# A change to a kernel

A Trainium2 kernel in Tile. Each change is traced through the code before it is run; then its result is given, and at the end why.

## The inputs

From the reference program:

~~~python
D_MODEL = 1024
BATCH = 1
SEQ = 1024
DEPTH = 2
N_MIXERS = 4
GRID_W = 64
EPS = 1e-6
D_FF = 4 * D_MODEL
ROPE_THETA = 10000.0
NA_HEADS = 16
NA_HEAD_DIM = D_MODEL // NA_HEADS
NA_WIN_ROWS = 8
NA_WIN_COLS = 16
NA_Q_ROWS = 2
NA_COL_BLOCK = NA_WIN_COLS
NA_COL_BAND = 2 * NA_WIN_COLS
GDN_HEADS = 8
GDN_DK = D_MODEL // GDN_HEADS
GDN_DV = D_MODEL // GDN_HEADS
GDN_CONV = 5
GDN_CHUNK = 64
MLA_HEADS = 16
MLA_Q_RANK = 3 * D_MODEL // 4
MLA_KV_RANK = D_MODEL // 4
MLA_NOPE = 64
MLA_ROPE = 32
MLA_V = 64
MLA_Q_BLOCK = 128
RET_HEADS = 8
RET_DK = D_MODEL // RET_HEADS
RET_DV = 2 * D_MODEL // RET_HEADS
RET_CHUNK = 128
kernel_name = 'hybrid_bidir_na_gdn_mla_retention'
~~~

The reference program's inputs, by name, type and shape:

~~~text
x: float32 [1, 1024, 1024]
na_norm: float32 [1, 1024]
na_w_qkv: float32 [1, 1024, 3072]
na_rpb: float32 [1, 16, 15, 31]
na_w_o: float32 [1, 1024, 1024]
gdn_norm: float32 [1, 1024]
gdn_w_in: float32 [1, 1024, 4128]
gdn_conv: float32 [1, 3072, 5]
gdn_a_log_f: float32 [1, 8]
gdn_a_log_b: float32 [1, 8]
gdn_dt_bias_f: float32 [1, 8]
gdn_dt_bias_b: float32 [1, 8]
gdn_o_norm: float32 [1, 128]
gdn_w_o: float32 [1, 1024, 1024]
mla_norm: float32 [0, 1024]
mla_w_in: float32 [0, 1024, 1056]
mla_q_norm: float32 [0, 768]
mla_w_uq: float32 [0, 768, 1536]
mla_kv_norm: float32 [0, 256]
mla_w_ukv: float32 [0, 256, 2048]
mla_w_o: float32 [0, 1024, 1024]
ret_norm: float32 [0, 1024]
ret_w_in: float32 [0, 1024, 6144]
ret_gn: float32 [0, 2048]
ret_w_o: float32 [0, 2048, 1024]
mlp_norm: float32 [2, 1024]
mlp_w1: float32 [2, 1024, 4096]
mlp_w2: float32 [2, 4096, 1024]
final_norm: float32 [1024]
~~~

## The kernel

This version passes the check below. Parts that the changes do not touch are left out, as marked.

~~~python
from collections import deque
from contextlib import ExitStack, contextmanager
import concourse.bass as bass
import concourse.tile as tile
from concourse import mybir
from concourse._compat import with_exitstack
FP32 = mybir.dt.float32
F32R = mybir.dt.float32r
AF = mybir.ActivationFunctionType
ALU = mybir.AluOpType
PSUM = bass.MemoryType.PSUM
DRAM = bass.MemoryType.DRAM
P = 128
S = 1024
D = 1024
ND = D // P
NT = S // P
HALF = 512
EPS = 1e-6
class Trunk:
    def __init__(self, ctx, tc, h):
        self.ctx, self.tc, self.nc, self.in_ = ctx, tc, tc.nc, h
        pool = lambda name, **k: ctx.enter_context(tc.tile_pool(name=name, bufs=1, **k))
        self.const = pool("const")
        self.sb = pool("sb")
        self.ps = pool("ps", space=PSUM)
        self.dram = pool("dram", space=DRAM)
        self.wk = self.pw = None
        nc = tc.nc
        c = self.const
        self.ident = c.tile([P, P], FP32, name="ident")
        nc.sync.dma_start(out=self.ident, in_=h["ident"])
        self.ones = c.tile([P, P], FP32, name="ones")
        nc.vector.memset(self.ones, 1.0)
        self.mhalf = c.tile([P, 1], FP32, name="mhalf")
        nc.vector.memset(self.mhalf, -0.5)
        self.phalf = c.tile([P, 1], FP32, name="phalf")
        nc.vector.memset(self.phalf, 0.5)
        self.n = 0
    @contextmanager
    def phase(self, name):
        with self.tc.tile_pool(name=name, bufs=1, reuse_waits="tile") as wk, \
                self.tc.tile_pool(name=name + "_ps", bufs=1, space=PSUM, reuse_waits="tile") as pw:
            self.wk, self.pw = wk, pw
            yield
    def work(self, tag, shape=None, bufs=1, dt=FP32):
        return self.wk.tile(shape or [P, S], dt, tag=tag, name=self.uid(tag), bufs=bufs)
    def bank(self, tag, shape, bufs):
        return self.pw.tile(shape, FP32, tag=tag, name=self.uid(tag), bufs=bufs)
    def uid(self, s):
        self.n += 1
        return f"{s}_{self.n}"
    def big(self, tag, name=None, bufs=1, dt=FP32, shape=None):
        return self.sb.tile(shape or [P, S], dt, tag=tag, name=self.uid(name or tag), bufs=bufs)
    def half(self, tag, bufs=2):
        return (self.wk if tag == "acc" else self.sb).tile([P, HALF], FP32, tag=tag, name=self.uid(tag), bufs=bufs)
    def gain(self, src, tag):
        t = self.const.tile([P, ND], FP32, name=tag)
        self.nc.sync.dma_start(out=t, in_=src.rearrange("(a p) -> p a", p=P))
        return t
    def weight(self, src):
        nc = self.nc
        out = []
        for r0 in range(0, src.shape[0], HALF):
            nk = min(HALF, src.shape[0] - r0) // P
            raw = self.wraw()
            nc.sync.dma_start(out=raw[:, :nk], in_=src[r0:r0 + nk * P].rearrange("(a p) c -> p a c", p=P))
            out += self.split_w(raw, nk)
        return out
    def wraw(self):
        return self.sb.tile([P, 4, P], FP32, tag="wraw", name=self.uid("wraw"), bufs=3)
    def split_w(self, raw, nk=4):
        nc = self.nc
        hi = self.sb.tile([P, 4, P], F32R, tag="whi", name=self.uid("whi"), bufs=3)
        lo = self.sb.tile([P, 4, P], F32R, tag="wlo", name=self.uid("wlo"), bufs=3)
        nc.scalar.copy(out=hi[:, :nk], in_=raw[:, :nk])
        nc.vector.tensor_tensor(out=lo[:, :nk], in0=raw[:, :nk], in1=hi[:, :nk].bitcast(FP32), op=ALU.subtract)
        return [(hi[:, k], lo[:, k]) for k in range(nk)]
    def job(self, w, xs, evac):
        nc = self.nc
        for half in range(2):
            sl = slice(half * HALF, (half + 1) * HALF)
            ps = self.ps.tile([P, HALF], FP32, tag="mm", name=self.uid("mm"), bufs=2)
            n, last = 0, 3 * len(w) - 1
            for (whi, wlo), (xhi, xlo) in zip(w, xs):
                for a, b in ((whi, xhi), (whi, xlo), (wlo, xhi)):
                    nc.tensor.matmul(out=ps, lhsT=a, rhs=b[:, sl], start=n == 0, stop=n == last)
                    n += 1
            evac(half, sl, ps)
    def norm_tile(self, d, gain, st):
        nc = self.nc
        h = self.h[d]
        hi = self.big(f"xhi{d}", dt=F32R)
        lo = self.big(f"xlo{d}", dt=F32R)
        nc.scalar.activation(out=hi, in_=h, func=AF.Copy, scale=gain[:, d:d + 1])
        nc.vector.scalar_tensor_tensor(out=lo, in0=h, scalar=gain[:, d:d + 1], in1=hi.bitcast(FP32),
                                       op0=ALU.mult, op1=ALU.subtract)
        st["x"].append((hi, lo))
        self.sumsq(d, st)
    def sumsq(self, d, st):
# ... lines 101 to 103 left out
        for half in range(2):
            hv = self.h[d][:, half * HALF:(half + 1) * HALF]
            acc = st["acc"][half]
            if d == 0:
                nc.scalar.activation(out=acc, in_=hv, func=AF.Square)
            else:
                sq = self.half("r2")
                nc.scalar.activation(out=sq, in_=hv, func=AF.Square)
                nc.gpsimd.tensor_tensor(out=acc, in0=acc, in1=sq, op=ALU.add)
    def rstd_cols(self, acc):
        nc = self.nc
        ps = self.ps.tile([P, NT], FP32, tag="mm", name=self.uid("mm"), bufs=2)
        for t in range(NT):
            nc.tensor.matmul(out=ps[:, t:t + 1], lhsT=acc[t // 4][:, (t % 4) * P:(t % 4 + 1) * P], rhs=self.ones[:, 0:1],
                             start=True, stop=True)
        r = self.sb.tile([P, NT], FP32, tag="rcol", name=self.uid("rcol"), bufs=2)
        nc.vector.tensor_scalar(out=r, in0=ps, scalar1=1.0 / D, scalar2=EPS, op0=ALU.mult, op1=ALU.add)
        nc.gpsimd.tensor_tensor(out=r, in0=r, in1=self.mhalf.broadcast_to([P, NT]), op=ALU.pow)
        return r
    def norm_end(self, st):
        nc = self.nc
        st["rcol"] = r = self.rstd_cols(st["acc"])
        st["rstd"] = rstd = self.big("rstd")
        for half in range(2):
            ps = self.ps.tile([P, HALF], FP32, tag="mm", name=self.uid("mm"), bufs=2)
            for j in range(4):
                t = half * 4 + j
                nc.tensor.matmul(out=ps[:, j * P:(j + 1) * P], lhsT=r[:, t:t + 1].broadcast_to([P, P]),
                                 rhs=self.ident, start=True, stop=True)
            nc.scalar.copy(out=rstd[:, half * HALF:(half + 1) * HALF], in_=ps)
        return st
    def load_x(self, gain):
# ... lines 136 to 142 left out
        st = {"x": []}
        for d in range(ND):
            h = self.work(f"h{d}")
            for half in range(2):
                ps = self.ps.tile([P, HALF], FP32, tag="mm", name=self.uid("mm"), bufs=2)
# ... lines 148 to 154 left out
        return self.norm_end(st)
    def mlp(self, st, w1, w2, after, reorder=False):
        nc = self.nc
        x, rstd = st["x"], st["rstd"]
        nblk = w1.shape[1] // D
        for b in range(nblk):
            a = []
            for f in range(ND):
                c0 = b * D + f * P
                ahi = self.work(f"ahi{f}", dt=F32R)
                alo = self.work(f"alo{f}", dt=F32R)
                def evac(half, sl, ps):
                    r = self.half("r")
                    q = self.half("r2")
                    nc.vector.scalar_tensor_tensor(out=r, in0=ps, scalar=0.0, in1=rstd[:, sl], op0=ALU.max, op1=ALU.mult)
                    nc.scalar.activation(out=ahi[:, sl], in_=r, func=AF.Square)
                    nc.gpsimd.tensor_tensor(out=q, in0=r, in1=r, op=ALU.mult)
                    nc.vector.tensor_tensor(out=alo[:, sl], in0=q, in1=ahi[:, sl].bitcast(FP32), op=ALU.subtract)
                self.job(self.weight(w1[:, c0:c0 + P]), x, evac)
                a.append((ahi, alo))
            for d in range(ND):
                moved = reorder and b == nblk - 1
                hn = self.big("rstd", name="hseq") if moved else self.h[d]
                def evac(half, sl, ps):
                    h = self.h[d]
                    if moved:
                        v = lambda a: a.rearrange("p (t r c) -> p t r c", r=16, c=8)
                        out = hn.rearrange("p (r t c) -> p t r c", r=16, c=8)[:, 4 * half:4 * half + 4]
                        for t in range(4):
                            nc.vector.tensor_tensor(out=out[:, t], in0=v(ps)[:, t], in1=v(h[:, sl])[:, t], op=ALU.add)
                    else:
                        nc.vector.tensor_tensor(out=h[:, sl], in0=ps, in1=h[:, sl], op=ALU.add)
# ... lines 187 to 196 left out
        for half in range(2):
# ... lines 198 to 208 left out
    def final_end(self, st):
        nc = self.nc
        r = self.rstd_cols(st["acc"])
        for t in range(NT):
            nat = st["nat"][t]
            if t % 2:
                nc.scalar.activation(out=nat, in_=nat, func=AF.Copy, scale=r[:, t:t + 1])
            else:
                nc.vector.tensor_scalar(out=nat, in0=nat, scalar1=r[:, t:t + 1], scalar2=None, op0=ALU.mult)
            nc.sync.dma_start(out=self.out[t * P:(t + 1) * P, :], in_=nat)
    NEG = -1.0e30
    def na_bias_table(self, rpb):
        nc = self.nc
        tab = self.dram.tile([16, 8, 15, 56], FP32, name="natab")
# ... lines 223 to 233 left out
    def na(self, st, wqkv, rpb):
# ... lines 235 to 238 left out
        for cg in range(2):
# ... lines 240 to 249 left out
            for t in range(NT):
                tk = slice(t * P, (t + 1) * P)
                ps = self.ps.tile([P, HALF], FP32, tag="mm", name=self.uid("mm"), bufs=2)
# ... lines 253 to 265 left out
        def load_bias(n):
            for hh in range(2):
                for r in range(16):
                    r0 = min(max(r - 4, 0), 8)
                    d0 = 7 + r0 - r
                    nc.sync.dma_start(out=bias[n % 2 * 2 + hh][r * 8:r * 8 + 8, r0:r0 + 8, :], in_=tab[2 * n + hh, :, d0:d0 + 8, :])
        load_bias(0)
        o = []
        for n in range(8):
            q, k = self.work(f"qk{n % 2 * 2}"), self.work(f"qk{n % 2 * 2 + 1}")
            def evac_q(half, sl, ps):
                nc.vector.scalar_tensor_tensor(out=q[:, sl], in0=ps, scalar=0.125, in1=rstd[:, sl], op0=ALU.mult, op1=ALU.mult)
            def evac_k(half, sl, ps):
                nc.vector.tensor_tensor(out=k[:, sl], in0=ps, in1=rstd[:, sl], op=ALU.mult)
# ... lines 280 to 285 left out
            for t4 in range(2):
                ops = self.bank("o", [P, HALF], 2)
                for t in range(4 * t4, 4 * t4 + 4):
# ... lines 289 to 293 left out
                    for hh in range(2):
# ... lines 295 to 313 left out
                        if hh == 0:
                            nc.scalar.copy(out=pt, in_=tps[:, :w])
                        else:
                            nc.vector.tensor_copy(out=pt, in_=tps[:, :w])
                        pts.append(pt)
                    for j in range(nb):
                        for hh in range(2):
                            c = (2 * n + hh) * 64
                            nc.tensor.matmul(out=ops[64 * hh:64 * hh + 64, (t % 4) * P:(t % 4 + 1) * P],
                                             lhsT=v[b0 + j][:, c:c + 64], rhs=pts[hh][:, j * P:(j + 1) * P],
                                             start=j == 0, stop=j == nb - 1)
                nc.scalar.copy(out=on[:, t4 * HALF:(t4 + 1) * HALF], in_=ops)
        y = []
        for n in range(8):
            hi, lo = self.big(f"xhi{n}", dt=F32R), self.big(f"xlo{n}", dt=F32R)
            nc.scalar.copy(out=hi, in_=o[n])
            nc.vector.tensor_tensor(out=lo, in0=o[n], in1=hi.bitcast(FP32), op=ALU.subtract)
            y.append((hi, lo))
        return y
    def out_proj(self, y, wo, after):
        nc = self.nc
        for d in range(ND):
            def evac(half, sl, ps):
                h = self.h[d]
                nc.vector.tensor_tensor(out=h[:, sl], in0=ps, in1=h[:, sl], op=ALU.add)
            self.job(self.weight(wo[:, d * P:(d + 1) * P]), y, evac)
            after(d)
    def spill(self, d):
        if d == 0:
            self.hs = self.dram.tile([ND, P, S], FP32, tag="hs", name=self.uid("hs"), bufs=1)
        self.nc.sync.dma_start(out=self.hs[d], in_=self.h[d])
    def unspill(self):
        self.h = []
        for d in range(ND):
            h = self.work(f"h{d}")
            self.nc.sync.dma_start(out=h, in_=self.hs[d])
            self.h.append(h)
    def gdn_consts(self):
        nc = self.nc
        self.masks = []
        for i in range(4):
            m = self.wk.tile([P, P], F32R, tag=f"mask{i}", name=self.uid("mask"), bufs=1)
            raw = self.half("r")[:, :P]
            nc.sync.dma_start(out=raw, in_=self.in_["masks"][i])
            nc.scalar.copy(out=m, in_=raw)
            self.masks.append(m)
    def gdn_gates(self, st, w, a_log, dt):
        nc = self.nc
# ... lines 362 to 368 left out
        rstd = st["rstd"]
        def evac(half, sl, ps):
            nc.vector.tensor_tensor(out=bgt[0:32, sl], in0=ps[0:32], in1=rstd[0:32, sl], op=ALU.mult)
        self.job(wt, st["x"], evac)
        nps = self.bank("pa", [P, 8, 2, 2, 8], 2)
        for b in range(8):
# ... lines 375 to 385 left out
        for d in range(2):
            nc.scalar.activation(out=beta[:, d], in_=nps[:, :, 0, d], func=AF.Tanh, scale=0.5)
            nc.vector.tensor_tensor(out=x[:, d], in0=nps[:, :, 1, d], in1=row[:, 0, d].unsqueeze(1).broadcast_to([P, 8, 8]), op=ALU.add)
        nc.vector.tensor_scalar(out=beta, in0=beta, scalar1=1.0, scalar2=0.5, op0=ALU.add, op1=ALU.mult)
        nc.vector.scalar_tensor_tensor(out=e, in0=x, scalar=-1.0, in1=x, op0=ALU.mult, op1=ALU.min)
        nc.scalar.activation(out=e, in_=e, func=AF.Exp)
        nc.vector.tensor_scalar(out=u, in0=e, scalar1=1.0, scalar2=None, op0=ALU.add)
        nc.scalar.activation(out=g, in_=u, func=AF.Ln)
        nc.vector.scalar_tensor_tensor(out=u, in0=u, scalar=-1.0, in1=e, op0=ALU.add, op1=ALU.subtract)
        nc.vector.tensor_tensor(out=g, in0=g, in1=u, op=ALU.subtract)
        nc.vector.scalar_tensor_tensor(out=g, in0=x, scalar=0.0, in1=g, op0=ALU.max, op1=ALU.add)
        for d in range(2):
            nc.vector.scalar_tensor_tensor(out=g[:, d], in0=g[:, d], scalar=-1.0,
                                           in1=row[:, 1, d].unsqueeze(1).broadcast_to([P, 8, 8]), op0=ALU.mult, op1=ALU.mult)
        self.ghi = self.wk.tile(sh, F32R, tag="ghi", name=self.uid("ghi"), bufs=1)
        self.glo = self.work("glo", sh)
        nc.scalar.copy(out=self.ghi, in_=g)
        nc.vector.tensor_tensor(out=self.glo, in0=g, in1=self.ghi.bitcast(FP32), op=ALU.subtract)
        le, ge, gt, lt = [m.bitcast(FP32) for m in self.masks]
        self.eG, self.eK, self.eL = [self.work(t, sh) for t in ("eG", "eK", "eL")]
        for dst, ms in ((self.eG, (le, ge)), (self.eK, (gt, lt)), (self.eL, (self.ones, self.ones))):
            ps = self.bank("pa", sh, 2)
            for d in range(2):
                nc.tensor.matmul(out=ps[:, d], lhsT=ms[d], rhs=g[:, d], start=True, stop=True)
            nc.scalar.activation(out=dst, in_=ps, func=AF.Exp)
    def conv_job(self, jobs, st, w, cw, out):
        nc, rstd = self.nc, st["rstd"]
        xp = self.xps[self.nxp % 2]
        self.nxp += 1
        dst = []
        def evac(half, sl, ps):
            nc.vector.tensor_tensor(out=xp[:, 2 + half * HALF:2 + (half + 1) * HALF], in0=ps, in1=rstd[:, sl], op=ALU.mult)
        def first():
            dst.append(out())
            nc.scalar.activation(out=dst[0], in_=xp[:, 0:S], func=AF.Copy, scale=cw[:, 0:1])
        def tap(t):
            nc.vector.scalar_tensor_tensor(out=dst[0], in0=xp[:, t:t + S], scalar=cw[:, t:t + 1], in1=dst[0], op0=ALU.mult, op1=ALU.add)
        def last():
            nc.scalar.activation(out=dst[0], in_=dst[0], func=AF.Silu)
        jobs.add(w, st["x"], evac, [first] + [lambda t=t: tap(t) for t in range(1, 5)] + [last])
    def qk_jobs(self, jobs, h, hd, st, w, cw):
        def out(i):
            if "qk" not in hd:
                hd["qk"] = self.work("qk", [P, 2, S], 3)
            return hd["qk"][:, i]
        for i, c0 in ((0, D), (1, 0)):
            self.conv_job(jobs, st, w[:, c0 + h * P:c0 + (h + 1) * P], cw[:, c0 // P + h], lambda i=i: out(i))
    def vz_jobs(self, jobs, h, hd, st, w, cw):
        nc, rstd = self.nc, st["rstd"]
        def vt():
            hd["vt"] = self.work("vt")
            return hd["vt"]
        self.conv_job(jobs, st, w[:, 2 * D + h * P:2 * D + (h + 1) * P], cw[:, 16 + h], vt)
        def evac(half, sl, ps):
            if half == 0:
                hd["z"] = self.work("z", bufs=2)
            nc.vector.tensor_tensor(out=hd["z"][:, sl], in0=ps, in1=rstd[:, sl], op=ALU.mult)
        jobs.add(w[:, 3 * D + h * P:3 * D + (h + 1) * P], st["x"], evac,
                 [lambda: nc.scalar.activation(out=hd["z"], in_=hd["z"], func=AF.Silu)])
    def gdn_prep(self, h, hd):
        nc = self.nc
        qk = hd["qk"]
        le, ge, gt, lt = self.masks
        nps = self.bank("pa", [P, 2, 8], 2)
        for i in range(2):
            sqs = []
            for half in range(2):
                sq = self.half("r2")
                nc.scalar.activation(out=sq, in_=qk[:, i, half * HALF:(half + 1) * HALF], func=AF.Square)
                sqs.append(sq)
            yield
            for b in range(8):
                nc.tensor.matmul(out=nps[:, i, b:b + 1], lhsT=sqs[b // 4][:, (b % 4) * P:(b % 4 + 1) * P],
                                 rhs=self.ones[:, 0:1], start=True, stop=True)
        E = self.work("E", [P, 2, 8, P], 2)
        rhs = {}
        def product(i):
            d, bs = i % 2, slice(i // 2 * 4, i // 2 * 4 + 4)
            m = ((le, ge)[d]).bitcast(FP32).unsqueeze(1).broadcast_to([P, 4, P])
            for tag, gg in (("r", self.ghi.bitcast(FP32)), ("r2", self.glo)):
                t = self.sb.tile([P, 4, P], F32R, tag=tag, name=self.uid(tag), bufs=2)
                nc.gpsimd.tensor_tensor(out=t, in0=m, in1=gg[:, d, bs, h:h + 1].broadcast_to([P, 4, P]), op=ALU.mult)
                rhs[i, tag] = t
        product(0)
        nrm, s, vsc = self.work("nrm", [P, 2, 8], 2), self.work("s", [P, 2, 8], 2), self.work("vsc", [P, 8], 2)
        rc = self.work("nq", [P, 8])
        nc.vector.tensor_scalar(out=nrm, in0=nps, scalar1=EPS, scalar2=None, op0=ALU.add)
        nc.vector.reciprocal(out=rc, in_=nrm[:, 0])
        nc.vector.tensor_tensor(out=s, in0=self.beta[:, :, :, h], in1=rc.unsqueeze(1).broadcast_to([P, 2, 8]), op=ALU.mult)
        product(1)
        yield
        yield
        L = self.work("L", [P, 2, 8, P])
        hd.update(nrm=nrm, s=s, vsc=vsc, L=L, A=E)
        def products(b2):
            ps = self.bank("pa", [P, 2, 2, P], 2)
            for j in range(2):
                sl = slice((2 * b2 + j) * P, (2 * b2 + j + 1) * P)
                nc.tensor.matmul(out=ps[:, j], lhsT=qk[:, 0, sl], rhs=qk[:, :, sl], start=True, stop=True)
            return ps
        def scale(b2, ps):
            for d in range(2):
                for j in range(2):
                    b = 2 * b2 + j
                    nc.vector.scalar_tensor_tensor(out=L[:, d, b], in0=ps[:, j, 0], scalar=s[:, d, b:b + 1], in1=E[:, d, b],
                                                   op0=ALU.mult, op1=ALU.mult)
                bs = slice(2 * b2, 2 * b2 + 2)
                nc.vector.tensor_tensor(out=E[:, d, bs], in0=ps[:, :, 1], in1=E[:, d, bs], op=ALU.mult)
        for i in range(4):
            d, bs = i % 2, slice(i // 2 * 4, i // 2 * 4 + 4)
            ps = self.bank("pa", [P, 4, P], 2)
            for j, tag in enumerate(("r", "r2")):
                nc.tensor.matmul(out=ps, lhsT=(gt, lt)[d], rhs=rhs[i, tag], start=j == 0, stop=j == 1)
            if i < 2:
                product(i + 2)
            yield
            nc.scalar.activation(out=E[:, d, bs], in_=ps, func=AF.Exp)
            sg = 1 if d == 0 else -1
            nc.gpsimd.affine_select(out=E[:, d, bs], in_=E[:, d, bs], pattern=[[0, 4], [sg, P]], compare_op=ALU.is_ge,
                                    fill=0.0, base=0, channel_multiplier=-sg)
            yield
            if i % 2:
                for b2 in (i - 1, i):
                    ps = products(b2)
                    yield
                    scale(b2, ps)
                    yield
        ld = self.work("ld", [P, 8, 32])
        dsc = self.dram.tile([2, 8, 4, 32, 32], FP32, tag="dsc", name=self.uid("dsc"), bufs=2)
        for k in range(4):
            r = slice(32 * k, 32 * k + 32)
            nc.vector.transpose(out=ld[r], in_=L[r, 0, :, r])
            nc.sync.dma_start(out=dsc[1, :, k].rearrange("b j i -> j b i"), in_=L[r, 1, :, r])
        nc.sync.dma_start(out=dsc[0].rearrange("b s j i -> (s j) b i"), in_=ld)
        lp = self.work("lp", [P, 32, 32])
        for par in range(2):
            nc.sync.dma_start(out=lp[64 * par:64 * par + 64], in_=dsc.rearrange("d b s j i -> (d b s) j i"))
        xi = self.work("xi", [P, 32, 16])
        tmp = self.work("xt", [P, 136])
# ... lines 525 to 535 left out
        dsr = self.dram.tile([2, 2, 8, 4, 32, 16], FP32, tag="dsr", name=self.uid("dsr"), bufs=2)
        nc.sync.dma_start(out=dsr.rearrange("e d b s j i -> (e d b s) j i"), in_=xi)
        hd["dsr"] = dsr
        yield
    def gdn_levels(self, hd):
        nc = self.nc
        L, Y, X, dsr = hd["L"], self.Y, self.X, hd["dsr"]
        xd, yd = self.work("xd", [P, 2, 8, 32]), self.work("yd", [P, 2, 8, 32])
        xr = self.work("lp", [P, 2, 8, 2, 16])
        for d in range(2):
            for par in range(2):
                nc.sync.dma_start(out=xr[:, d, :, par], in_=dsr[par, d].rearrange("b s j i -> (s j) b i"))
        nc.scalar.copy(out=xd[:, 0].rearrange("p b (m e) -> p b m e", e=2), in_=xr[:, 0].rearrange("p b e m -> p b m e"))
        nc.scalar.copy(out=yd[:, 1].rearrange("p b (m e) -> p b m e", e=2), in_=xr[:, 1].rearrange("p b e m -> p b m e"))
        nc.vector.transpose(out=yd[:, 0].rearrange("p b i -> p (b i)"), in_=xd[:, 0].rearrange("p b i -> p (b i)"))
        nc.vector.transpose(out=xd[:, 1].rearrange("p b i -> p (b i)"), in_=yd[:, 1].rearrange("p b i -> p (b i)"))
        yield
        R = [slice(32 * k, 32 * k + 32) for k in range(4)]
        pairs = ((0, 0, 1), (0, 2, 3), (1, 1, 0), (1, 3, 2))
        pp = self.bank("pa", [P, 8, 32], 2)
        for b in range(8):
            for d, a, z in pairs:
                nc.tensor.matmul(out=pp[R[z], b], lhsT=L[R[a], d, b, R[z]], rhs=xd[R[a], d, b], start=True, stop=True)
            if b % 4 == 3:
                yield
        p1 = self.work("ld", [P, 8, 32])
        nc.vector.tensor_copy(out=p1, in_=pp)
        for k in range(4):
            nc.scalar.copy(out=Y[R[k], :, :, R[k]], in_=yd[R[k], :, :, :])
            d, o = k // 2, k % 2
            nc.vector.tensor_copy(out=X[R[k], :, 32 * o:32 * o + 32], in_=xd[R[k], d])
        yield
        yp = self.bank("pa", [P, 8, 32], 2)
        xps = self.bank("pa", [P, 8, 32], 2)
        for b in range(8):
            for d, z in ((0, 1), (1, 2)):
                nc.tensor.matmul(out=xps[R[z], b], lhsT=yd[R[z], d, b], rhs=p1[R[z], b], start=True, stop=True)
        nc.vector.tensor_scalar(out=X[R[1], :, 0:32], in0=xps[R[1]], scalar1=-1.0, scalar2=None, op0=ALU.mult)
        nc.vector.tensor_scalar(out=X[R[2], :, 32:64], in0=xps[R[2]], scalar1=-1.0, scalar2=None, op0=ALU.mult)
        for b in range(8):
            for d, a, z in pairs:
                nc.tensor.matmul(out=yp[R[a], b], lhsT=p1[R[z], b], rhs=yd[R[z], d, b], start=True, stop=True)
        yield
        for d, a, z in pairs:
            nc.scalar.mul(out=Y[R[a], d, :, R[z]], in_=yp[R[a]], mul=-1.0)
        H = (slice(0, 64), slice(64, 128))
        pp = self.bank("pa", [P, 8, 64], 2)
        for b in range(8):
            for d in range(2):
                a, z = H[d], H[1 - d]
                nc.tensor.matmul(out=pp[z, b], lhsT=L[a, d, b, z], rhs=X[a, b], start=True, stop=True)
        yield
        p2 = self.half("r").rearrange("p (b c) -> p b c", c=64)
        nc.vector.tensor_copy(out=p2, in_=pp)
        yield
        yp = self.bank("pa", [P, 8, 64], 2)
        for b in range(8):
            for d in range(2):
                a, z = H[d], H[1 - d]
                nc.tensor.matmul(out=yp[a, b], lhsT=p2[z, b], rhs=Y[z, d, b, z], start=True, stop=True)
        yield
        for d in range(2):
            nc.scalar.mul(out=Y[H[d], d, :, H[1 - d]], in_=yp[H[d]], mul=-1.0)
    def gdn_scan(self, h, hd, onorm):
        nc = self.nc
        qk, s, A, vt = hd["qk"], hd["s"], hd["A"], hd["vt"]
        kn, vs = self.work("kn", [P, 8, P]), self.work("vs", [P, 8, P])
        for half in range(2):
            hs = slice(half * 4, half * 4 + 4)
            for src in (qk[:, 0], vt):
                ps = self.bank("pa", [P, 4, P], 2)
                for j in range(4):
                    b = half * 4 + j
                    nc.tensor.transpose(out=ps[:, j], in_=src[:, b * P:(b + 1) * P], identity=self.ident)
                yield
                if src is vt:
                    nc.vector.tensor_tensor(out=vs[:, hs], in0=ps, in1=hd["vsc"][:, hs].unsqueeze(2).broadcast_to([P, 4, P]), op=ALU.mult)
                else:
                    nc.scalar.copy(out=kn[:, hs], in_=ps)
        o = self.work("o", [P, 8, P])
        neG = self.work("neG", [P, 2, 8])
        nc.vector.tensor_scalar(out=neG, in0=self.eG[:, :, :, h], scalar1=-1.0, scalar2=None, op0=ALU.mult)
        state = [None, None]
        late = []
        def outputs():
            banks = []
            for t, d, b, vn, S_ in late:
                oo = self.bank("oo", [P, 2, P], 2)
                banks.append(oo)
                nc.tensor.matmul(out=oo[:, 0], lhsT=A[:, d, b], rhs=vn, start=True, stop=True)
                if S_ is not None:
                    nc.tensor.matmul(out=oo[:, 1], lhsT=qk[:, 1, b * P:(b + 1) * P], rhs=S_, start=True, stop=True)
            for oo, (t, d, b, vn, S_) in zip(banks, late):
                yield
                if t < 4:
                    nc.scalar.copy(out=o[:, b], in_=oo[:, 0])
                else:
                    nc.vector.tensor_tensor(out=o[:, b], in0=oo[:, 0], in1=o[:, b], op=ALU.add)
                if S_ is not None:
                    nc.vector.scalar_tensor_tensor(out=o[:, b], in0=oo[:, 1], scalar=self.eG[:, d, b, h:h + 1], in1=o[:, b], op0=ALU.mult, op1=ALU.add)
            late.clear()
        for t in range(8):
            bl = (t, 7 - t)
            ch = [self.bank("ch", [P, 4, P], 2) for _ in range(2)]
            kd, r, vn = [None] * 2, [None] * 2, [None] * 2
            for d in range(2):
                if t:
                    nc.tensor.matmul(out=ch[d][:, 0], lhsT=qk[:, 0, bl[d] * P:(bl[d] + 1) * P], rhs=state[d], start=True, stop=True)
            if t < 7:
                for d in range(2):
                    kd[d] = self.work("kd", [P, P], 2)
                    nc.scalar.activation(out=kd[d], in_=kn[:, bl[d]], func=AF.Copy, scale=self.eK[:, d, bl[d], h:h + 1])
            for d in range(2):
                r[d] = vs[:, bl[d]]
                if t:
                    r[d] = self.work("rr", [P, P], 2)
                    nc.vector.scalar_tensor_tensor(out=r[d], in0=ch[d][:, 0], scalar=neG[:, d, bl[d]:bl[d] + 1], in1=vs[:, bl[d]], op0=ALU.mult, op1=ALU.add)
            out = outputs() if late else iter(())
            next(out, None)
            yield
            for d in range(2):
                nc.tensor.matmul(out=ch[d][:, 1], lhsT=self.Y[:, d, bl[d]], rhs=r[d], start=True, stop=True)
            for d in range(2):
                vn[d] = self.work("vn", [P, P], 2)
                if d:
                    nc.scalar.activation(out=vn[d], in_=ch[d][:, 1], func=AF.Copy, scale=s[:, d, bl[d]:bl[d] + 1])
                else:
                    nc.vector.tensor_scalar(out=vn[d], in0=ch[d][:, 1], scalar1=s[:, d, bl[d]:bl[d] + 1], scalar2=None, op0=ALU.mult)
            next(out, None)
            yield
            old = list(state)
            if t < 7:
                for d in range(2):
                    nc.tensor.matmul(out=ch[d][:, 2], lhsT=kd[d], rhs=vn[d], start=True, stop=True)
                for d in range(2):
                    Sn = self.work(f"S{d}", [P, P], 2)
                    if old[d] is None:
                        nc.scalar.copy(out=Sn, in_=ch[d][:, 2])
                    else:
                        nc.vector.scalar_tensor_tensor(out=Sn, in0=old[d], scalar=self.eL[:, d, bl[d], h:h + 1], in1=ch[d][:, 2], op0=ALU.mult, op1=ALU.add)
                    state[d] = Sn
            for _ in out:
                pass
            yield
            late += [(t, d, bl[d], vn[d], old[d]) for d in range(2)]
        yield from outputs()
        ss, nq = self.work("ss", [P, 8]), self.work("nq", [P, 8])
        for b in range(8):
            jk = self.work("rr", [P, P], 2)
            nc.scalar.activation(out=jk, in_=o[:, b], func=AF.Square, accum_out=ss[:, b:b + 1])
            if b % 2:
                yield
        nc.vector.tensor_scalar(out=nq, in0=hd["nrm"][:, 1], scalar1=P * EPS, scalar2=None, op0=ALU.mult)
        nc.vector.scalar_tensor_tensor(out=ss, in0=ss, scalar=1.0 / P, in1=nq, op0=ALU.mult, op1=ALU.add)
        nc.gpsimd.tensor_tensor(out=ss, in0=ss, in1=self.mhalf.broadcast_to([P, 8]), op=ALU.pow)
        yield
        yield
        nc.vector.tensor_tensor(out=o, in0=o, in1=ss.unsqueeze(2).broadcast_to([P, 8, P]), op=ALU.mult)
        yield
        z = hd["z"]
        for half in range(2):
            ps = self.bank("pa", [P, 4, P], 2)
            for j in range(4):
                nc.tensor.transpose(out=ps[:, j], in_=o[:, half * 4 + j], identity=self.ident)
            yield
            sl = slice(half * HALF, (half + 1) * HALF)
            nc.vector.scalar_tensor_tensor(out=z[:, sl], in0=ps.rearrange("p a b -> p (a b)"), scalar=onorm, in1=z[:, sl], op0=ALU.mult, op1=ALU.mult)
        nc.sync.dma_start(out=self.ys[h], in_=z)
    def gdn(self, st, w, conv, a_log, dt, onorm, wo):
        with self.tc.manual_schedule(engines=ENGINES):
            return self.gdn_body(st, w, conv, a_log, dt, onorm, wo)
    def gdn_body(self, st, w, conv, a_log, dt, onorm, wo):
        nc = self.nc
        cw = self.work("cw", [P, 24, 5])
        nc.sync.dma_start(out=cw, in_=conv.rearrange("(a p) t -> p a t", p=P))
        on = self.work("on", [P, 1])
        nc.sync.dma_start(out=on, in_=onorm.unsqueeze(1))
        self.gdn_consts()
        self.xps = [self.work(f"xp{i}", [P, S + 4]) for i in range(2)]
        self.nxp = 0
        for xp in self.xps:
            nc.vector.memset(xp[:, 0:2], 0.0)
            nc.vector.memset(xp[:, S + 2:S + 4], 0.0)
        self.Y = self.work("Y", [P, 2, 8, P])
        nc.gpsimd.memset(self.Y, 0.0)
        self.X = self.work("X", [P, 8, 64])
        nc.gpsimd.memset(self.X, 0.0)
        self.ys = self.dram.tile([8, P, S], FP32, tag="ys", name=self.uid("ys"), bufs=1)
        heads = [{} for _ in range(8)]
        jobs = Jobs(self)
        qk = lambda h: self.qk_jobs(jobs, h, heads[h], st, w, cw) if h < 8 else None
        vz = lambda h: self.vz_jobs(jobs, h, heads[h], st, w, cw) if h < 8 else None
        self.gdn_gates(st, w[:, 4 * D:4 * D + 32], a_log, dt)
        qk(0)
        jobs.flush()
        qk(1)
        jobs.mix([self.gdn_prep(0, heads[0])], 22)
        vz(0)
        jobs.flush()
        for h in range(8):
            qk(h + 2)
            vz(h + 1)
            chains = [self.gdn_levels(heads[h])]
            if h < 7:
                chains.append(lambda: self.gdn_prep(h + 1, heads[h + 1]))
            chains.append(lambda: self.gdn_scan(h, heads[h], on))
            jobs.mix(chains, 60 if h < 7 else 40)
        out = []
        for h in range(8):
            y = self.xps[h % 2][:, 0:S]
            nc.sync.dma_start(out=y, in_=self.ys[h])
            hi, lo = self.big(f"xhi{h}", dt=F32R), self.big(f"xlo{h}", dt=F32R)
            nc.scalar.copy(out=hi, in_=y)
            nc.vector.tensor_tensor(out=lo, in0=y, in1=hi.bitcast(FP32), op=ALU.subtract)
            out.append((hi, lo))
        return out
ENGINES = {mybir.EngineType.PE, mybir.EngineType.DVE, mybir.EngineType.Activation, mybir.EngineType.Pool}
class Jobs:
    def __init__(self, tr):
        self.tr, self.todo, self.posts, self.n, self.busy = tr, deque(), deque(), 0, False
        self.gen = self.quanta()
    def add(self, w, xs, evac, posts=()):
        self.todo.append({"src": w, "xs": xs, "evac": evac, "posts": list(posts)})
    def load(self, job):
        nc, src = self.tr.nc, job["src"]
        job["raw"], job["w"] = [], []
        for r0 in range(0, src.shape[0], HALF):
            nk = min(HALF, src.shape[0] - r0) // P
            raw = self.tr.wraw()
            nc.sync.dma_start(out=raw[:, :nk], in_=src[r0:r0 + nk * P].rearrange("(a p) c -> p a c", p=P))
            job["raw"].append((raw, nk))
    def split(self, job):
        if job["raw"]:
            job["w"] += self.tr.split_w(*job["raw"].pop(0))
    def quanta(self):
        tr, nc = self.tr, self.tr.nc
        while True:
            if not self.todo:
                self.n += 1
                self.post()
                yield False
                continue
            job = self.todo.popleft()
            self.busy = True
            if "raw" not in job:
                self.load(job)
            while job["raw"]:
                self.split(job)
            w = job["w"]
            nk = len(w)
            nxt = None
            for half in range(2):
                sl = slice(half * HALF, (half + 1) * HALF)
                ps = tr.ps.tile([P, HALF], FP32, tag="mm", name=tr.uid("mm"), bufs=2)
                for k, ((whi, wlo), (xhi, xlo)) in enumerate(zip(w, job["xs"])):
                    self.post()
                    q = half * nk + k
                    if self.todo and nxt is None and q < nk:
                        nxt = self.todo[0]
                        if "raw" not in nxt:
                            self.load(nxt)
                    if nxt and q in (nk // 2 + 1, nk + nk // 2 + 1):
                        self.split(nxt)
                    for i, (a, b) in enumerate(((whi, xhi), (whi, xlo), (wlo, xhi))):
                        nc.tensor.matmul(out=ps, lhsT=a, rhs=b[:, sl], start=k == 0 and i == 0, stop=k == nk - 1 and i == 2)
                    self.n += 1
                    if k < nk - 1:
                        yield True
                self.posts.appendleft((self.n + 1, lambda half=half, sl=sl, ps=ps, job=job: job["evac"](half, sl, ps)))
                if half:
                    self.posts.extend((self.n + 1, f) for f in job["posts"])
                    self.busy = False
                yield True
    def post(self):
        if self.posts and self.posts[0][0] <= self.n:
            self.posts.popleft()[1]()
            return True
        return False
    def step(self):
        return next(self.gen)
    def flush(self):
        while self.step():
            pass
        while self.posts:
            self.posts.popleft()[1]()
    def left(self):
        return sum(2 * (j["src"].shape[0] // P) for j in self.todo)
    def mix(self, chains, steps):
        total, done, i = self.left(), 0, 0
        for c in chains:
            for _ in (c() if callable(c) else c):
                i += 1
                if not self.todo and not self.busy:
                    self.step()
                while done < total * i / steps and self.step():
                    done += 1
        while done < total and self.step():
            done += 1
INS = ["x", "na_norm", "na_w_qkv", "na_rpb", "na_w_o", "gdn_norm", "gdn_w_in", "gdn_conv", "gdn_a_log_f", "gdn_a_log_b",
       "gdn_dt_bias_f", "gdn_dt_bias_b", "gdn_o_norm", "gdn_w_o", "mlp_norm", "mlp_w1", "mlp_w2", "final_norm",
       "ident", "masks"]
def consts():
    import numpy as np
    t = np.arange(P)
    le = t[:, None] <= t[None, :]
    return {"ident": np.eye(P, dtype=np.float32),
            "masks": np.stack([le, le.T, ~le, ~le.T]).astype(np.float32)}
@with_exitstack
def trunk(ctx: ExitStack, tc: tile.TileContext, a: dict, out: bass.AP):
# ... lines 845 to 851 left out
        st = t.load_x(g_na)
    with t.phase("na"):
        y = t.na(st, a["na_w_qkv"][0], a["na_rpb"][0])
    st, fin = {"x": []}, {}
    with t.phase("mlp0"):
        t.unspill()
        t.out_proj(y, a["na_w_o"][0], lambda d: t.norm_tile(d, g_m0, st))
        t.norm_end(st)
        st0, st = st, {"x": []}
        def after(d):
            t.norm_tile(d, g_gdn, st)
            t.spill(d)
        t.mlp(st0, a["mlp_w1"][0], a["mlp_w2"][0], after, reorder=True)
        t.norm_end(st)
    with t.phase("gdn"):
        y = t.gdn(st, a["gdn_w_in"][0], a["gdn_conv"][0], [a["gdn_a_log_f"][0], a["gdn_a_log_b"][0]],
                  [a["gdn_dt_bias_f"][0], a["gdn_dt_bias_b"][0]], a["gdn_o_norm"][0], a["gdn_w_o"][0])
    st = {"x": []}
    with t.phase("mlp1"):
        t.unspill()
        t.out_proj(y, a["gdn_w_o"][0], lambda d: t.norm_tile(d, g_m1, st))
        t.norm_end(st)
        t.mlp(st, a["mlp_w1"][1], a["mlp_w2"][1], lambda d: t.final_tile(d, g_fin, fin))
        t.final_end(fin)
def kernel(**inputs):
    import numpy as np
    import concourse.bacc as bacc
    from concourse.bass_utils import run_bass_kernel_spmd
    nc = bacc.Bacc("TRN2", target_bir_lowering=False, num_devices=1)
    data = {**inputs, **consts()}
    arrays, args = {}, {}
    for name in INS:
        v = np.ascontiguousarray(data[name])
        arrays[f"in_{name}_dram"] = v
        args[name] = nc.dram_tensor(f"in_{name}_dram", v.shape, mybir.dt.from_np(v.dtype), kind="ExternalInput").ap()
    out = nc.dram_tensor("out_0_dram", (1, S, D), FP32, kind="ExternalOutput").ap()
    with tile.TileContext(nc) as tc:
        trunk(tc, args, out[0])
    r = run_bass_kernel_spmd(nc, [arrays], core_ids=[0])
    return r.results[0]["out_0_dram"]
~~~

## The check

Each version is built for the chip and then run in the instruction-level simulator with its race detector on. The run must end, and the outputs must be finite and agree with the reference within bounds. A version can fail by a data race, a semaphore race, a deadlock, NaN or inf, wrong values, a read of memory that it has not written, or a refusal by the build. The simulator fills memory that was never written with NaN and refuses most reads of bytes that still belong to an earlier tile. Tile gives a tile its slot at its first write; tiles of one tag take their slots in the order in which the code first writes them, while other ready work may be reordered; a deadlock over slots is found when the kernel is built.

## Change 1, to the kernel above

~~~diff
--- before.py
+++ after.py
@@ -17,6 +17,8 @@
 NT = S // P
 HALF = 512
 EPS = 1e-6
+STEPS = 62
+PRINT = True
 class Trunk:
     def __init__(self, ctx, tc, h):
         self.ctx, self.tc, self.nc, self.in_ = ctx, tc, tc.nc, h
@@ -408,7 +410,7 @@
             for d in range(2):
                 nc.tensor.matmul(out=ps[:, d], lhsT=ms[d], rhs=g[:, d], start=True, stop=True)
             nc.scalar.activation(out=dst, in_=ps, func=AF.Exp)
-    def conv_job(self, jobs, st, w, cw, out):
+    def conv_job(self, jobs, st, w, cw, out, ready=lambda: True):
         nc, rstd = self.nc, st["rstd"]
         xp = self.xps[self.nxp % 2]
         self.nxp += 1
@@ -422,7 +424,7 @@
             nc.vector.scalar_tensor_tensor(out=dst[0], in0=xp[:, t:t + S], scalar=cw[:, t:t + 1], in1=dst[0], op0=ALU.mult, op1=ALU.add)
         def last():
             nc.scalar.activation(out=dst[0], in_=dst[0], func=AF.Silu)
-        jobs.add(w, st["x"], evac, [first] + [lambda t=t: tap(t) for t in range(1, 5)] + [last])
+        jobs.add(w, st["x"], evac, [first] + [lambda t=t: tap(t) for t in range(1, 5)] + [last], ready)
     def qk_jobs(self, jobs, h, hd, st, w, cw):
         def out(i):
             if "qk" not in hd:
@@ -435,14 +437,14 @@
         def vt():
             hd["vt"] = self.work("vt")
             return hd["vt"]
-        self.conv_job(jobs, st, w[:, 2 * D + h * P:2 * D + (h + 1) * P], cw[:, 16 + h], vt)
+        self.conv_job(jobs, st, w[:, 2 * D + h * P:2 * D + (h + 1) * P], cw[:, 16 + h], vt, lambda: self.vt_free == h)
         def evac(half, sl, ps):
             if half == 0:
                 hd["z"] = self.work("z", bufs=2)
             nc.vector.tensor_tensor(out=hd["z"][:, sl], in0=ps, in1=rstd[:, sl], op=ALU.mult)
         jobs.add(w[:, 3 * D + h * P:3 * D + (h + 1) * P], st["x"], evac,
                  [lambda: nc.scalar.activation(out=hd["z"], in_=hd["z"], func=AF.Silu)])
-    def gdn_prep(self, h, hd):
+    def gdn_prep(self, h, hd, jobs):
         nc = self.nc
         qk = hd["qk"]
         le, ge, gt, lt = self.masks
@@ -491,6 +493,7 @@
                                                    op0=ALU.mult, op1=ALU.mult)
                 bs = slice(2 * b2, 2 * b2 + 2)
                 nc.vector.tensor_tensor(out=E[:, d, bs], in0=ps[:, :, 1], in1=E[:, d, bs], op=ALU.mult)
+        jobs.hold = True
         for i in range(4):
             d, bs = i % 2, slice(i // 2 * 4, i // 2 * 4 + 4)
             ps = self.bank("pa", [P, 4, P], 2)
@@ -503,13 +506,13 @@
             sg = 1 if d == 0 else -1
             nc.gpsimd.affine_select(out=E[:, d, bs], in_=E[:, d, bs], pattern=[[0, 4], [sg, P]], compare_op=ALU.is_ge,
                                     fill=0.0, base=0, channel_multiplier=-sg)
+        jobs.hold = False
+        yield
+        for b2 in range(4):
+            ps = products(b2)
             yield
-            if i % 2:
-                for b2 in (i - 1, i):
-                    ps = products(b2)
-                    yield
-                    scale(b2, ps)
-                    yield
+            scale(b2, ps)
+            yield
         ld = self.work("ld", [P, 8, 32])
         dsc = self.dram.tile([2, 8, 4, 32, 32], FP32, tag="dsc", name=self.uid("dsc"), bufs=2)
         for k in range(4):
@@ -596,7 +599,7 @@
         yield
         for d in range(2):
             nc.scalar.mul(out=Y[H[d], d, :, H[1 - d]], in_=yp[H[d]], mul=-1.0)
-    def gdn_scan(self, h, hd, onorm):
+    def gdn_scan(self, h, hd):
         nc = self.nc
         qk, s, A, vt = hd["qk"], hd["s"], hd["A"], hd["vt"]
         kn, vs = self.work("kn", [P, 8, P]), self.work("vs", [P, 8, P])
@@ -608,6 +611,8 @@
                     b = half * 4 + j
                     nc.tensor.transpose(out=ps[:, j], in_=src[:, b * P:(b + 1) * P], identity=self.ident)
                 yield
+                if src is vt and half:
+                    self.vt_free = h + 1
                 if src is vt:
                     nc.vector.tensor_tensor(out=vs[:, hs], in0=ps, in1=hd["vsc"][:, hs].unsqueeze(2).broadcast_to([P, 4, P]), op=ALU.mult)
                 else:
@@ -679,6 +684,9 @@
             yield
             late += [(t, d, bl[d], vn[d], old[d]) for d in range(2)]
         yield from outputs()
+        hd["o"] = o
+    def gdn_out(self, h, hd, onorm):
+        nc, o = self.nc, hd["o"]
         ss, nq = self.work("ss", [P, 8]), self.work("nq", [P, 8])
         for b in range(8):
             jk = self.work("rr", [P, P], 2)
@@ -712,7 +720,7 @@
         nc.sync.dma_start(out=on, in_=onorm.unsqueeze(1))
         self.gdn_consts()
         self.xps = [self.work(f"xp{i}", [P, S + 4]) for i in range(2)]
-        self.nxp = 0
+        self.nxp = self.vt_free = 0
         for xp in self.xps:
             nc.vector.memset(xp[:, 0:2], 0.0)
             nc.vector.memset(xp[:, S + 2:S + 4], 0.0)
@@ -729,17 +737,21 @@
         qk(0)
         jobs.flush()
         qk(1)
-        jobs.mix([self.gdn_prep(0, heads[0])], 22)
+        jobs.mix([self.gdn_prep(0, heads[0], jobs)], 22)
         vz(0)
         jobs.flush()
         for h in range(8):
             qk(h + 2)
             vz(h + 1)
-            chains = [self.gdn_levels(heads[h])]
+            first = [self.gdn_levels(heads[h])]
+            if h:
+                first.append(self.gdn_out(h - 1, heads[h - 1], on))
+            chains = [lambda: together(first)]
             if h < 7:
-                chains.append(lambda: self.gdn_prep(h + 1, heads[h + 1]))
-            chains.append(lambda: self.gdn_scan(h, heads[h], on))
-            jobs.mix(chains, 60 if h < 7 else 40)
+                chains.append(lambda: self.gdn_prep(h + 1, heads[h + 1], jobs))
+            chains.append(lambda: self.gdn_scan(h, heads[h]))
+            jobs.mix(chains, STEPS)
+        jobs.mix([self.gdn_out(7, heads[7], on)], 9)
         out = []
         for h in range(8):
             y = self.xps[h % 2][:, 0:S]
@@ -750,12 +762,21 @@
             out.append((hi, lo))
         return out
 ENGINES = {mybir.EngineType.PE, mybir.EngineType.DVE, mybir.EngineType.Activation, mybir.EngineType.Pool}
+def together(gens):
+    gens = list(gens)
+    while gens:
+        for g in list(gens):
+            if next(g, gens) is gens:
+                gens.remove(g)
+            else:
+                yield
 class Jobs:
     def __init__(self, tr):
         self.tr, self.todo, self.posts, self.n, self.busy = tr, deque(), deque(), 0, False
+        self.hold = False
         self.gen = self.quanta()
-    def add(self, w, xs, evac, posts=()):
-        self.todo.append({"src": w, "xs": xs, "evac": evac, "posts": list(posts)})
+    def add(self, w, xs, evac, posts=(), ready=lambda: True):
+        self.todo.append({"src": w, "xs": xs, "evac": evac, "posts": list(posts), "ready": ready})
     def load(self, job):
         nc, src = self.tr.nc, job["src"]
         job["raw"], job["w"] = [], []
@@ -803,14 +824,14 @@
                         yield True
                 self.posts.appendleft((self.n + 1, lambda half=half, sl=sl, ps=ps, job=job: job["evac"](half, sl, ps)))
                 if half:
-                    self.posts.extend((self.n + 1, f) for f in job["posts"])
+                    self.posts.extend((self.n + 1, f, job["ready"]) for f in job["posts"])
                     self.busy = False
                 yield True
     def post(self):
         if self.posts and self.posts[0][0] <= self.n:
-            self.posts.popleft()[1]()
-            return True
-        return False
+            late = self.posts[0][2:]
+            if not late or (not self.hold and late[0]()):
+                self.posts.popleft()[1]()
     def step(self):
         return next(self.gen)
     def flush(self):
@@ -829,6 +850,7 @@
                     self.step()
                 while done < total * i / steps and self.step():
                     done += 1
+        if PRINT: print("steps", i, "of", steps, "done", done, total)
         while done < total and self.step():
             done += 1
 INS = ["x", "na_norm", "na_w_qkv", "na_rpb", "na_w_o", "gdn_norm", "gdn_w_in", "gdn_conv", "gdn_a_log_f", "gdn_a_log_b",
~~~

### Trace

1. The hunks in order.
 - Constants `STEPS = 62`, `PRINT = True`.
 - `conv_job` gains `ready` and passes it to `jobs.add`. `vz_jobs` passes `lambda: self.vt_free == h` (tag `vt`, bufs 1).
 - `gdn_prep` takes `jobs`, sets `jobs.hold` around the four-trip `E` loop, and runs the four `products`/`scale` pairs after it (PSUM tag `pa`, tiles `E`, `L`).
 - `gdn_scan` loses `onorm` and sets `self.vt_free = h + 1` after the last `vt` transposes. Its tail becomes `gdn_out` (tags `ss`, `nq`, `rr`, `pa`, `z`, DRAM `ys`).
 - `gdn_body` interleaves `gdn_levels(h)` with `gdn_out(h-1)` through `together`; one more mix runs `gdn_out(7)`.
 - `Jobs` gets `hold`, a `ready` entry and a three-element post tuple; `post` returns nothing; `mix` prints.

2. Names. `gdn_out` binds `nc` and `o`, takes `onorm`, and the moved body reads `hd["nrm"]`, `hd["z"]`, `self.ys` and `h`. `hd["o"] = o` is set at the end of the scan generator, and `gdn_out(h-1)` starts only in the next trip. `vt_free` starts at 0 on the `self.nxp = self.vt_free = 0` line. `post`'s former return value is used by none of its callers. `flush` calls element `[1]`, valid for two or three elements. Every name has its writer first.

3. Step counts, needed for the rest. `gdn_levels` yields 1+2+1+1+1+1+1 = 8 times. `gdn_out` yields 4+2+1+2 = 9. Printed `gdn_prep` yields 2+2+4+1+8+1 = 18, and lines 525 to 535 are left out; the old printed sum of 21 against the constant 22 suggests one more there, on which step figures below depend, but no order. `gdn_scan` yields 4+24+2 = 30. A middle trip thus takes about 66 steps against 62. In `mix`, `done` then reaches the total before the end and further `step()` calls return False or pump posts, which is harmless; trip 0, at about 57, is finished by the trailing `while done < total`.

4. Does `together` starve the two `pa` slots? Under the fixed order a tile is safe if its predecessor's readers come earlier in the code. Rounds: levels segment 2 allocates `pp`, 4 reads it; segment 5 allocates `yp` and `xps`, reads `xps`, and 6 reads `yp`, then allocates the 64-wide `pp`; 7 reads that into `p2`; 8 allocates the last `yp`; 9 reads it. Out segments 1 to 7 allocate no `pa`. Segment 8 allocates its first `ps` beside `yp`: two live tiles. Levels segment 9 then emits the reads of `yp`; out segment 9 reads its `ps` and only then allocates the second. Never more than two tiles await an unissued reader. The demand for both slots at segment 5 coincides with out segment 5, which uses no `pa`.

5. Do other tags live longer now? `o` (bufs 1): `gdn_out(h-1)` finishes inside `together`, before `gdn_scan(h)` writes the next `o`. `nq` in `gdn_prep(h+1)` also follows. `nrm` (bufs 2): head h+1 takes the slot of h-1, whose last reader, out segment 5, is earlier. `qk` (bufs 3): head h+2 takes h-1's slot, last read in `outputs` of trip h-1; `gdn_out` does not touch it. `rr`: `jk` tiles all precede the scan's `rr`.

6. `z` (bufs 2) is now read one trip later. In trip h, `z(h+1)` reuses `z(h-1)`. It is first written by the evacuation after quantum 48+8 = 56 of 64, so near step 56·62/64 = 54. `gdn_out(h-1)` ends by step 17. In trip 6 only `vz(7)` is queued, total 32, and half 0 of z ends at quantum 24, step 46. Again after 17. The Silu post of `z(h+1)` is pumped early in trip h+1, ahead of `gdn_out(h+1)` in trip h+2; for head 7, trip 7 pumps one post per step.

7. Can delayed posts let an evacuation overwrite `xp` before its taps? Evacuations go in with `appendleft` and have no gate, so this is the real hazard. The jobs alternate `xps`: in a full trip k uses one, q the other, v the first again. k ends at quantum 16, so its six posts start near 17. In trip h≥1 `hold` covers about steps 21 to 25, leaving one or two posts until about quantum 27. v's half-0 evacuation, the next writer of that buffer, comes near 41. q's posts start near 33 and end near 39; the next trip's k, or v in the q buffer's turn, writes it later still.
 First mix: `hold` spans steps 4 to 8, quanta 6 to 12, before k(1)'s posts exist; `flush` afterwards emits v(0)'s evacuation eight quanta later, behind k(1)'s posts. No early overwrite occurs.

8. The `vt` gate. v(h+1) ends at quantum 48, step 46; `gdn_scan(h)` sets `vt_free = h+1` at about step 17+19+4 = 40. Its posts go out at quanta 49 to 54, so `hd["vt"]` exists before `gdn_scan(h+1)`, and equality holds until that scan moves it.
 Trip 6 differs: v(7) ends at quantum 16, step 31, and its posts sit until step 40, quantum 20. From there to 32 there are about eleven post slots for six posts and one z evacuation. No other conv job follows v(7), so its `xp` stays intact. The gate opens after the second-half transposes of `vt` have been emitted, so the new `vt` waits only on earlier PE work. v(0) finds `vt_free == 0`.

9. Is moving the products legal? All four `(d, bs)` pieces of `E` are exponentiated and masked before `products(0)`; `scale` then reads the same `E[:, d, b]` and writes `L` and `E` as before. In the loop each `pa` tile is read by the Exp before the next allocation of the trip after it. `product(i + 2)` still follows the matmuls reading the older `r`/`r2` tiles. `L` (bufs 1) is rewritten after `together` has run out `gdn_levels`. `hold` is always cleared, since `mix` exhausts the generator. That closes it.

10. End of the phase. `gdn_out(7)` runs before the loop that loads `self.ys[h]` into `xps`, and every tap has been emitted by then. `lambda: together(first)` is called within its own trip, so the late binding sees the right list. Operands on GpSimd are unchanged, with no PSUM among them; the Trainium skill's PSUM page bars that engine from PSUM. The semaphore waits are generated from these accesses; no manual ones were added or removed.

11. Weighing. No fault was found. The riskiest new access is the delayed reading of `xp` by gated posts, closed by `vt_free` opening at step 40 before v's posts at 46, and by the lack of a later conv job in trip 6. Next is sharing `pa` in `together`, closed by the count of two in step 4. The forecast is a pass, with doubt left for the omitted lines of `gdn_prep`.

Verdict before the run: it passes the check (chance of passing: 90 in 100).

### Result

The version passed the check.

## Why change 1 passed

A near version deadlocked:

~~~text
DeadlockException: Deadlock detected!
Tile whi_3764_17723 (needed by I-17725, InstTensorCopy from kernel.py::78) is waiting for a slot of tag 'whi' of pool 'sb' (bufs=3); all of that tag's slots are held by whi_3459_16519, whi_3490_16675, whi_3761_17717.
Tile wraw_3784_17861 (needed by I-17862, InstDMACopy from kernel.py::69) is waiting for a slot of tag 'wraw' of pool 'sb' (bufs=3); all of that tag's slots are held by wraw_3763_17721, wraw_3772_17787, wraw_3775_17793.
Tile vt_3503_16816 (needed by I-16817, InstActivation from kernel.py::422) is waiting for a slot of tag 'vt' of pool 'gdn' (bufs=1); all of that tag's slots are held by vt_3380_16154.
[cut]
~~~

From that version to this one:

~~~diff
--- before.py
+++ after.py
@@ -411,5 +411,5 @@
                 nc.tensor.matmul(out=ps[:, d], lhsT=ms[d], rhs=g[:, d], start=True, stop=True)
             nc.scalar.activation(out=dst, in_=ps, func=AF.Exp)
-    def conv_job(self, jobs, st, w, cw, out):
+    def conv_job(self, jobs, st, w, cw, out, ready=lambda: True):
         nc, rstd = self.nc, st["rstd"]
         xp = self.xps[self.nxp % 2]
@@ -425,5 +425,5 @@
         def last():
             nc.scalar.activation(out=dst[0], in_=dst[0], func=AF.Silu)
-        jobs.add(w, st["x"], evac, [first] + [lambda t=t: tap(t) for t in range(1, 5)] + [last])
+        jobs.add(w, st["x"], evac, [first] + [lambda t=t: tap(t) for t in range(1, 5)] + [last], ready)
     def qk_jobs(self, jobs, h, hd, st, w, cw):
         def out(i):
@@ -438,5 +438,5 @@
             hd["vt"] = self.work("vt")
             return hd["vt"]
-        self.conv_job(jobs, st, w[:, 2 * D + h * P:2 * D + (h + 1) * P], cw[:, 16 + h], vt)
+        self.conv_job(jobs, st, w[:, 2 * D + h * P:2 * D + (h + 1) * P], cw[:, 16 + h], vt, lambda: self.vt_free == h)
         def evac(half, sl, ps):
             if half == 0:
@@ -612,4 +612,6 @@
                     nc.tensor.transpose(out=ps[:, j], in_=src[:, b * P:(b + 1) * P], identity=self.ident)
                 yield
+                if src is vt and half:
+                    self.vt_free = h + 1
                 if src is vt:
                     nc.vector.tensor_tensor(out=vs[:, hs], in0=ps, in1=hd["vsc"][:, hs].unsqueeze(2).broadcast_to([P, 4, P]), op=ALU.mult)
@@ -719,5 +721,5 @@
         self.gdn_consts()
         self.xps = [self.work(f"xp{i}", [P, S + 4]) for i in range(2)]
-        self.nxp = 0
+        self.nxp = self.vt_free = 0
         for xp in self.xps:
             nc.vector.memset(xp[:, 0:2], 0.0)
@@ -774,6 +776,6 @@
         self.hold = False
         self.gen = self.quanta()
-    def add(self, w, xs, evac, posts=()):
-        self.todo.append({"src": w, "xs": xs, "evac": evac, "posts": list(posts)})
+    def add(self, w, xs, evac, posts=(), ready=lambda: True):
+        self.todo.append({"src": w, "xs": xs, "evac": evac, "posts": list(posts), "ready": ready})
     def load(self, job):
         nc, src = self.tr.nc, job["src"]
@@ -823,10 +825,12 @@
                 self.posts.appendleft((self.n + 1, lambda half=half, sl=sl, ps=ps, job=job: job["evac"](half, sl, ps)))
                 if half:
-                    self.posts.extend((self.n + 1, f, "late") for f in job["posts"])
+                    self.posts.extend((self.n + 1, f, job["ready"]) for f in job["posts"])
                     self.busy = False
                 yield True
     def post(self):
-        if self.posts and self.posts[0][0] <= self.n and not (self.hold and len(self.posts[0]) > 2):
-            self.posts.popleft()[1]()
+        if self.posts and self.posts[0][0] <= self.n:
+            late = self.posts[0][2:]
+            if not late or (not self.hold and late[0]()):
+                self.posts.popleft()[1]()
     def step(self):
         return next(self.gen)
~~~

The tightest place is tag `vt`, taken with bufs 1, in the trip with h = 6. Only `vz(7)` is queued there: 32 quanta over 62 steps. v(7) ends at quantum 16, step 30. Ungated, its `first` post would come at quantum 19, step 35. The `vt` transposes of `gdn_scan(6)` follow 8 + 9 + 18 steps of levels, output and printed prep, so the last are emitted about step 39. Full trips are safe even ungated: `first` falls at quantum 51, step 49.

The version holds because v's posts carry `lambda: self.vt_free == h`, and `self.vt_free = h + 1` runs only after the second-half transposes of `vt` have been emitted.

The near version tested only `hold`. Its message shows an InstActivation, matching `first`, whose `vt` waits for the one slot held by an older `vt`. Likely these are heads 7 and 6. Under `manual_schedule(engines=ENGINES)` the early Activation instruction likely blocks the later `nc.scalar.copy(out=kn[:, hs], in_=ps)`, hence the `pa` banks and the transposes that would free `vt`. The `whi` and `wraw` lines are likely knock-on.

The deciding rules are a slot given at first write, which comes from the check's statement, and the fixed order per engine under `manual_schedule`; the message confirms the full slot.

On a chip. No chip run of this version is shown, and a pass in the simulator leaves that open.

The trace in hindsight. The forecast was right. Step 8 decided it: it singles out trip 6 and closes the `vt` slot by the gate's place after the transposes. Step 11 ranks `xp` first, but the near run shows `vt` was the tight place.

False numbers:
- Step 8, "quanta 49 to 54": the evacuation goes at 50 and the six posts at 51 to 56.
- Step 8, "quantum 16, step 31": step 30.
- Step 8, "step 40, quantum 20": quantum 21, since 32·40/62 = 20.6 rounds up.
- Step 6, "quantum 24, step 46": step 45.
- Step 11, "v's posts at 46": v's last quantum is at step 46; its posts start at step 49.
- Step 6, the Silu of `z(h+1)` "pumped early in trip h+1": that holds for trip 0 only. Trips 1 to 6 run at least 65 steps, so the pumps after the last quantum emit it at step 63 of trip h itself, head 7's included.

None changes an order. The 19 prep steps rest on the left-out lines; 18 gives the same order. The pass settles that doubt for the simulator.

To carry over. When deferred work first-writes a single-slot tag, compare its emission with that of the old tile's last reader in every trip, especially late trips where fewer queued jobs shift the pacing.
